# A change to a kernel

A Trainium2 kernel in Tile. Each change is traced through the code before it is run; then its result is given, and at the end why.

## The inputs

From the reference program:

~~~python
D_MODEL = 1024
BATCH = 1
SEQ = 2048
DEPTH = 1
CTX_LEN = 256
GRID_W = 64
M_HEADS = 4
M_DK = 128
M_DV = 128
M_QK = M_HEADS * M_DK
M_WIDTH = M_HEADS * M_DV
M_CHUNK = 128
CONV_K = 3
G_HEADS = 4
G_DK = 64
G_DV = 128
G_QK = G_HEADS * G_DK
G_WIDTH = G_HEADS * G_DV
G_RANK = 16
G_TAU = 16.0
G_CHUNK = 64
MIX_WIDTH = M_WIDTH + G_WIDTH
IN_COLS = 2 * M_QK + 2 * M_WIDTH + 4 * M_HEADS + 2 * G_QK + 2 * G_WIDTH + 2 * G_RANK
D_FF = ((8 * D_MODEL // 3 + 255) // 256) * 256
EPS = 1e-6
NEG = -1e30
kernel_name = "hymba_mlstm_gla_prefix_block"
_drawn_inputs = setup_inputs
def setup_inputs(seed: int = 0) -> dict:
    key = jax.random.key(seed)
    ks = jax.random.split(key, 24)
    f32 = jnp.float32
    D = D_MODEL
    def nrm(k, shape, s):
        return s * jax.random.normal(k, shape, f32)
    fb = jnp.linspace(3.0, 6.0, M_HEADS, dtype=f32)
    zb = jnp.zeros((M_HEADS,), f32)
    m_gate_base = jnp.concatenate([zb, fb, zb, fb])
    return {
        "x": nrm(ks[0], (BATCH, SEQ, D), 1.0),
        "c": nrm(ks[1], (BATCH, D), 1.0),
        "ctx": nrm(ks[2], (BATCH, CTX_LEN, D), 1.0),
        "c_ctx": nrm(ks[3], (D,), 1.0),
        "w_ada": nrm(ks[4], (DEPTH, D, 6 * D), 0.5 * D ** -0.5),
        "b_ada": nrm(ks[5], (DEPTH, 6 * D), 0.01),
        "g_mix": 1.0 + nrm(ks[6], (DEPTH, D), 0.02),
        "w_in": nrm(ks[7], (DEPTH, D, IN_COLS), D ** -0.5),
        "conv_w": nrm(ks[8], (DEPTH, CONV_K, CONV_K, 2 * M_QK), 1.0 / CONV_K),
        "m_gate_b": m_gate_base + nrm(ks[9], (DEPTH, 4 * M_HEADS), 0.1),
        "m_norm_g": 1.0 + nrm(ks[10], (DEPTH, M_WIDTH), 0.02),
        "g_gate_w": nrm(ks[11], (DEPTH, 2, G_RANK, G_QK), G_RANK ** -0.5),
        "g_gate_b": nrm(ks[12], (DEPTH, 2, G_QK), 0.01),
        "g_norm_g": 1.0 + nrm(ks[13], (DEPTH, G_WIDTH), 0.02),
        "w_out": nrm(ks[14], (DEPTH, MIX_WIDTH, D), MIX_WIDTH ** -0.5),
        "g_ffn": 1.0 + nrm(ks[15], (DEPTH, D), 0.02),
        "w_gu": nrm(ks[16], (DEPTH, D, 2 * D_FF), D ** -0.5),
        "w_down": nrm(ks[17], (DEPTH, D_FF, D), D_FF ** -0.5),
        "g_final": 1.0 + nrm(ks[18], (D,), 0.02),
    }
def setup_inputs(seed=0):
    import zlib
    import numpy as np
    out = dict(_drawn_inputs(seed))
    spreads = {}
    factors = {'ctx': 4.968,
     'c_ctx': 5.06,
     'b_ada': 4.703,
     'g_mix': 8.0,
     'm_norm_g': 64.0,
     'g_gate_w': 2.753,
     'g_gate_b': 64.0,
     'g_norm_g': 8.0,
     'g_ffn': 8.0,
     'g_final': 8.153,
     'conv_w': 5.372}
    for name, (base, spread) in spreads.items():
        noise = np.random.default_rng([zlib.crc32(name.encode()), seed]).standard_normal(out[name].shape)
        drawn = base * np.exp(spread * noise) if base else spread * noise
        out[name] = __import__('jax').numpy.asarray(drawn.astype(out[name].dtype))
    for name, factor in factors.items():
        out[name] = (out[name] * factor).astype(out[name].dtype)
    return out
~~~

## The kernel

This version passes the check below. Parts that the changes do not touch are left out, as marked.

~~~python
import math
from contextlib import ExitStack
import numpy as np
import concourse.bass as bass
import concourse.tile as tile
from concourse import mybir
from concourse._compat import with_exitstack
F32 = mybir.dt.float32
F32R = mybir.dt.float32r
U8 = mybir.dt.uint8
AF = mybir.ActivationFunctionType
ALU = mybir.AluOpType
P = 128
D = 1024
KT = 8
T = 2048
TCX = 256
NB = 4
BT = 512
NH = 4
DFF = 2816
FT = 22
FPARTS = [2, 4, 4, 4, 4, 4]
NEG = -1e30
EPS = 1e-6
DKS = 128.0 ** -0.5
LEVELS = [64, 32, 16, 8, 4, 2, 1]
RATE1 = 2
RATE2 = 1
C_BADA, C_GMIX, C_GFFN, C_GFIN, C_MN, C_GN, C_CONV, C_GGB, C_MGB, C_C, NPC = (
    0, 48, 56, 64, 72, 76, 80, 152, 156, 157, 173)
def unit_cols():
    r = np.arange
    u = {}
    for h in range(NH):
        u["q", h] = r(h * 128, h * 128 + 128)
        u["k", h] = r(512 + h * 128, 512 + h * 128 + 128)
        u["v", h] = r(1024 + h * 128, 1024 + h * 128 + 128)
        u["o", h] = r(1536 + h * 128, 1536 + h * 128 + 128)
        u["kq", h] = np.concatenate([r(2320 + h * 64, 2320 + h * 64 + 64), r(2064 + h * 64, 2064 + h * 64 + 64)])
        u["gv", h] = r(2576 + h * 128, 2576 + h * 128 + 128)
        u["gr", h] = r(3088 + h * 128, 3088 + h * 128 + 128)
    return u
UNIT_KEYS = [(n, h) for n in ("q", "k", "v", "o", "kq", "gv", "gr") for h in range(NH)]
UIDX = {k: i for i, k in enumerate(UNIT_KEYS)}
GATE_COLS = np.concatenate([np.arange(3600, 3632), np.arange(2048, 2052), np.arange(2056, 2060),
                            np.arange(2052, 2056), np.arange(2060, 2064)])
def pack(i):
    def units(w, cols):
        return np.ascontiguousarray(w[:, cols].reshape(KT, P, len(cols)).transpose(1, 0, 2))
    w_in = i["w_in"][0]
    uc = unit_cols()
    o = {}
    o["xT"] = i["x"][0].reshape(NB, BT, KT, P).transpose(0, 2, 3, 1)
    o["ctxT"] = i["ctx"][0].reshape(TCX, KT, P).transpose(1, 2, 0)
    o["win"] = np.stack([units(w_in, uc[k]) for k in UNIT_KEYS])
    o["wgate"] = units(w_in, GATE_COLS)
    o["wada0"] = i["w_ada"][0][:, :2 * D].reshape(KT, P, 2 * D)
    o["wada"] = np.stack([units(i["w_ada"][0], np.arange(u * P, u * P + P)) for u in range(16, 48)])
# ... lines 60 to 63 left out
    for n in FPARTS:
        blk = i["w_down"][0][f0 * P:(f0 + n) * P].reshape(n, P, KT, P)
        blk = blk.transpose(1, 2, 0, 3).reshape(P, n, KT, P).transpose(1, 0, 2, 3)
        wd.append(blk)
        f0 += n
    o["wdown"] = np.concatenate(wd)
    pc = np.zeros((P, NPC), np.float32)
    def col(c0, v):
        pc[:, c0:c0 + v.size // P] = v.reshape(-1, P).T
    col(C_BADA, i["b_ada"][0])
    col(C_GMIX, i["g_mix"][0])
# ... lines 75 to 78 left out
    cw = i["conv_w"][0].reshape(9, KT, P)
    pc[:, C_CONV:C_CONV + 72] = cw.transpose(2, 1, 0).reshape(P, 72)
    gb = i["g_gate_b"][0].reshape(2, NH, 64)
    pc[:64, C_GGB:C_GGB + 4] = gb[0].T
    pc[64:, C_GGB:C_GGB + 4] = gb[1].T
    mb = i["m_gate_b"][0]
    pc[32:48, C_MGB] = np.concatenate([mb[0:4], mb[8:12], mb[4:8], mb[12:16]])
    pc[:, C_C:C_C + 16] = np.stack([i["c"][0], i["c_ctx"]]).reshape(2, KT, P).transpose(2, 1, 0).reshape(P, 16)
    o["pc"] = pc
    gw = i["g_gate_w"][0]
    w2 = np.zeros((32, NH, P), np.float32)
    w2[:16, :, :64] = gw[0].reshape(16, NH, 64)
    w2[16:, :, 64:] = gw[1].reshape(16, NH, 64)
    o["w2"] = w2
    s = np.arange(P)
    o["ident"] = np.eye(P, dtype=np.float32)
    mneg = np.zeros((P, 2, P), np.float32)
    mneg[:, 0][s[:, None] > s[None]] = NEG
    mneg[:, 1][s[:, None] < s[None]] = NEG
    o["mneg"] = mneg
    lm = np.zeros((P, len(LEVELS), P), np.float32)
    for li, h in enumerate(LEVELS):
        lm[:, li] = (s[:, None] // h) == (s[None] // h)
    o["lmask"] = lm.reshape(P, len(LEVELS) * P)
    rm = np.ones((P, BT), np.float32)
    rm[:, ::P] = 0
    o["rmask"] = rm
    return {k: np.ascontiguousarray(v) for k, v in o.items()}
IN_SHAPES = dict(
    xT=(NB, KT, P, BT), ctxT=(KT, P, TCX), win=(28, P, KT, P), wgate=(P, KT, 48), wada0=(KT, P, 2 * D), wada=(32, P, KT, P),
    wout=(KT, P, KT, P), wgu=(2 * FT, P, KT, P), wdown=(FT, P, KT, P), pc=(P, NPC), w2=(32, NH, P),
    ident=(P, P), mneg=(P, 2, P), lmask=(P, len(LEVELS) * 128), rmask=(P, BT))
@with_exitstack
def block_kernel(ctx: ExitStack, tc: tile.TileContext, I, out, dbg=None, upto=99):
    nc = tc.nc
    V, G, S, PE = nc.vector, nc.gpsimd, nc.scalar, nc.tensor
    def dma(o, i):
        return nc.sync.dma_start(o, i)
    const = ctx.enter_context(tc.tile_pool(name="const", bufs=1))
    act = ctx.enter_context(tc.tile_pool(name="act", bufs=4))
    wp = ctx.enter_context(tc.tile_pool(name="wp", bufs=2))
    sp = ctx.enter_context(tc.tile_pool(name="sp", bufs=2))
    gen = ctx.enter_context(tc.tile_pool(name="gen", bufs=1))
    sm = ctx.enter_context(tc.tile_pool(name="sm", bufs=6))
    dr = ctx.enter_context(tc.tile_pool(name="dr", bufs=1, space=bass.MemoryType.DRAM))
    pmm = ctx.enter_context(tc.tile_pool(name="pmm", bufs=3, space=bass.MemoryType.PSUM))
    pps = ctx.enter_context(tc.tile_pool(name="pps", bufs=5, space=bass.MemoryType.PSUM))
    early_ctx = ExitStack()
    early = early_ctx.enter_context(tc.tile_pool(name="early", bufs=1))
    def ctile(shape, name, dt=F32, pool=const):
        return pool.tile(shape, dt, name=name)
    def alloc(tag, bufs):
        def f(shape=(P, BT), dt=F32):
            return gen.tile(list(shape), dt, name=tag, tag=tag, bufs=bufs)
        return f
    A_, B_, U_, M_ = alloc("ga", 5), alloc("gb", 5), alloc("gu", 4), alloc("gm", 4)
    def MM():
        return pmm.tile([P, BT], F32, name="mm")
    def PS(shape=(P, BT)):
        return pps.tile(list(shape), F32, name="ps")
    def small(n):
        return sm.tile([P, n], F32, name=f"sm{n}", tag=f"sm{n}")
    def dram(shape, name):
        return dr.tile(list(shape), F32, name=name)
    def loaded(name, shape, dt=F32, pool=const):
        t = ctile(shape, name, dt, pool)
        dma(t, I[name])
        return t
    def tb(b):
        return slice(b * BT, (b + 1) * BT)
    def cs(c):
        return slice(c * P, (c + 1) * P)
    pc = loaded("pc", [P, NPC])
    ident = loaded("ident", [P, P])
    cy = ctile([P, 16], "cy", pool=early)
    ct = ctile([P, 16], "ct", pool=early)
    V.tensor_scalar(cy, pc[:, C_C:C_C + 16], 0.5, None, ALU.mult)
    S.activation(ct, cy, AF.Tanh)
    csl = ctile([P, KT, 32], "csl", pool=early)
    G.memset(csl, 0.0)
    V.scalar_tensor_tensor(csl[:, :, 0:2], ct.rearrange("p (k c) -> p k c", c=2), 1.0,
                           cy.rearrange("p (k c) -> p k c", c=2), ALU.add, ALU.mult)
    cx1 = ctile([P, KT], "cx1")
    V.tensor_copy(cx1, csl[:, :, 0])
    ada = [act.tile([P, 4, 2 * D], F32, name="ada", tag="A") for _ in range(2)]
    for k in range(KT):
        dma(ada[k // 4][:, k % 4], I["wada0"][k])
    mrow = [PS() for _ in range(4)]
    for k in range(KT):
        for q in range(4):
            PE.matmul(mrow[q][0:32], csl[:, k], ada[k // 4][:, k % 4, q * BT:(q + 1) * BT], start=(k == 0), stop=(k == KT - 1))
    mrs = [M_() for _ in range(4)]
    for q in range(4):
        S.copy(mrs[q][0:32], mrow[q][0:32])
    modc = ctile([P, 48, 2], "modc")
    mps = PS()
    for u in range(16):
        PE.matmul(mps[:, 2 * u:2 * u + 2], mrs[u // 4][0:32, cs(u % 4)], ident[0:32, 0:2], start=True, stop=True)
    V.tensor_tensor(modc[:, 0:16], mps[:, 0:32].rearrange("p (u c) -> p u c", c=2),
                    pc[:, C_BADA:C_BADA + 16, None].broadcast_to([P, 16, 2]), ALU.add)
    a1 = ctile([P, 2, KT], "a1")
    b1 = ctile([P, 2, KT], "b1")
    for c in range(2):
        V.scalar_tensor_tensor(a1[:, c], modc[:, 8:16, c], 1.0, pc[:, C_GMIX:C_GMIX + 8], ALU.add, ALU.mult)
        V.tensor_copy(b1[:, c], modc[:, 0:8, c])
    ones = ctile([P, P], "ones")
# ... lines 185 to 187 left out
    convw = ctile([P, 72], "convw")
    V.tensor_scalar(convw, pc[:, C_CONV:C_CONV + 72], 0.5, None, ALU.mult)
    sgn = ctile([P, 1], "sgn")
    G.memset(sgn[0:64], 1.0 / 16)
# ... lines 192 to 195 left out
    ncol = ctile([P, 8], "ncol")
    V.tensor_scalar(ncol, pc[:, C_MN:C_MN + 8], 0.5, None, ALU.mult)
    d_kT = dram([NH, P, T], "d_kT")
    d_qT = dram([NH, P, T], "d_qT")
    d_v = dram([NH, NB, P, 4 * 129], "d_v")
    d_kq = dram([NH, P, T], "d_kq")
    d_gv = dram([NH, NB, P, BT], "d_gv")
    d_bt = dram([NH, P, T], "d_bt")
    d_btc = dram([NH, P, TCX], "d_btc")
    d_o = dram([8, P, T], "d_o")
    d_hn = dram([8, P, T], "d_hn")
    d_cf = dram([NH, P, 16, 129], "d_cf")
    d_cb = dram([NH, P, 16, 129], "d_cb")
    d_s = dram([NH, P, 16, P], "d_s")
    d_cf0 = dram([NH, P, 129], "d_cf0")
    d_s0 = dram([NH, P, P], "d_s0")
    d_zg = dram([16, T], "d_zg")
    d_zgc = dram([16, TCX], "d_zgc")
    d_nm = dram([P, P], "d_nm")
    d_bg = dram([2, P], "d_bg")
    d_mp = dram([2, P], "d_mp")
    def load_w(src, n=P):
        st = sp.tile([P, KT, n], F32, name="st", tag="st")
        dma(st, src)
        w = wp.tile([P, 2, KT, n], F32R, name="w", tag="w")
        S.copy(w[:, 0], st)
        G.tensor_tensor(w[:, 1], st, w[:, 0].bitcast(F32), ALU.subtract)
        return w
    def proj(w, h, n, m=P):
        ps = MM()
        o = ps[0:m, 0:n]
        for k in range(KT):
            PE.matmul(o, w[:, 0, k], h[:, k, 0], start=(k == 0), stop=False)
            PE.matmul(o, w[:, 0, k], h[:, k, 1], start=False, stop=False)
            PE.matmul(o, w[:, 1, k], h[:, k, 0], start=False, stop=(k == KT - 1))
        return o
    def rms_bc(sq_of, n, al):
        acc = al()
        for k in range(KT):
            if k == 0:
                S.activation(acc[:, :n], sq_of(0), AF.Square)
            else:
                t = al()
                S.activation(t[:, :n], sq_of(k), AF.Square)
                V.tensor_tensor(acc[:, :n], acc[:, :n], t[:, :n], ALU.add)
        nj = n // P
        ps = PS()
        for j in range(nj):
            PE.matmul(ps[:, 2 * j:2 * j + 2], acc[:, cs(j)], ones[:, 0:2], start=True, stop=True)
        r = small(4)
        V.tensor_scalar(r[:, :nj], ps[:, 0:2 * nj:2], 1.0 / D, EPS, ALU.mult, ALU.add)
        G.tensor_tensor(r[:, :nj], r[:, :nj], mhalf[:, :nj], ALU.pow)
        dg = al()
        for j in range(nj):
            V.tensor_scalar(dg[:, cs(j)], ident, r[:, j:j + 1], None, ALU.mult)
        bc = PS()
        PE.matmul(bc[:, :n], ones, dg[:, :n], start=True, stop=True)
        return bc
    def norm_mod(xs, n, Ac, Bc, h, al):
        bc = rms_bc(lambda k: xs[k][:, :n], n, al)
        for k in range(KT):
            t = al()
            V.scalar_tensor_tensor(t[:, :n], xs[k][:, :n], Ac[:, k:k + 1], bc[:, :n], ALU.mult, ALU.mult)
            S.activation(h[:, k, 0], t[:, :n], AF.Identity, bias=Bc[:, k:k + 1])
            V.scalar_tensor_tensor(h[:, k, 1], t[:, :n], Bc[:, k:k + 1], h[:, k, 0].bitcast(F32), ALU.add, ALU.subtract)
    hc = act.tile([P, KT, 2, TCX], F32R, name="hc", tag="A")
    cxv = []
    for k in range(4):
        v = U_().rearrange("p (a n) -> p a n", a=2)
        dma(v, I["ctxT"][2 * k:2 * k + 2].rearrange("k p n -> p k n"))
        cxv += [v[:, 0], v[:, 1]]
    norm_mod(cxv, TCX, a1[:, 1], b1[:, 1], hc, B_)
    mneg = loaded("mneg", [P, 2, P])
    lmask = ctile([P, len(LEVELS) * P], "lmask", U8)
    lst = sp.tile([P, KT, P], F32, name="st", tag="st").rearrange("p a b -> p (a b)")[:, :len(LEVELS) * P]
    dma(lst, I["lmask"])
    G.tensor_copy(lmask, lst)
    rmask = loaded("rmask", [P, BT], pool=early)
    w2 = loaded("w2", [32, NH, P], pool=early)
    zr = [ctile([P, 2, 4, 64], f"zr{i}") for i in range(2)]
    for t in zr:
        G.memset(t[0:64, 0], 0.0)
        G.memset(t[64:128, 1], 0.0)
    hT = []
    def make_h(b):
        h = act.tile([P, KT, 2, BT], F32R, name="hT", tag="A")
        xs = []
        for k in range(KT):
            t = A_() if k % 2 else U_()
            dma(t, I["xT"][b, k])
            xs.append(t)
        norm_mod(xs, BT, a1[:, 0], b1[:, 0], h, B_)
        hT.append(h)
    def bt_scan(glr, n, h, al):
        ps = PS()
        PE.matmul(ps[:, :n], w2[:, h], glr, start=True, stop=True)
        t = al()
        bias = pc[:, C_GGB + h:C_GGB + h + 1]
        S.activation(t[:, :n], ps[:, :n], AF.Abs, bias=bias)
        S.activation(t[:, :n], t[:, :n], AF.Exp, scale=-1.0)
        S.activation(t[:, :n], t[:, :n], AF.Ln, bias=1.0)
        m = al()
        V.tensor_scalar(m[:, :n], ps[:, :n], bias, 0.0, ALU.add, ALU.min)
        G.tensor_tensor(m[0:64, :n], m[0:64, :n], t[0:64, :n], ALU.subtract)
        G.tensor_tensor(m[64:128, :n], t[64:128, :n], m[64:128, :n], ALU.subtract)
        bt = al()
        V.tensor_tensor_scan(bt[0:64, :n], rmask[0:64, :n], m[0:64, :n], 0.0, ALU.mult, ALU.add)
        V.tensor_tensor_scan(bt[64:128, :n][:, ::-1], rmask[64:128, :n], m[64:128, :n][:, ::-1], 0.0, ALU.mult, ALU.add)
        return bt
    def to_tok(src, n):
        ps = PS()
        for j in range(n // P):
            PE.transpose(ps[:, cs(j)], src[:, cs(j)], ident)
        return ps
    def silu2(y, t, out_):
        S.activation(t, y, AF.Tanh)
        V.scalar_tensor_tensor(out_, t, 1.0, y, ALU.add, ALU.mult)
    def v_aug(src, n, t):
        ps = to_tok(src, n)
        nch = n // P
        tv = t[:, 0:nch * 129].rearrange("p (c e) -> p c e", e=129)
        S.copy(tv[:, :, 0:P], ps[:, :n].rearrange("p (c e) -> p c e", e=P))
        G.memset(tv[:, :, P:P + 1], 1.0)
        return tv
    def gla_kpp(kk, bt, n):
        nch = n // P
        e = B_()
        ev = e[:, :n].rearrange("p (c t) -> p c t", t=P)
        bv = bt[:, :n].rearrange("p (c t) -> p c t", t=P)
        G.tensor_tensor(ev[0:64], bv[0:64, :, P - 1:P].broadcast_to([64, nch, P]), bv[0:64], ALU.subtract)
        G.tensor_tensor(ev[64:128], bv[64:128], bv[64:128, :, 0:1].broadcast_to([64, nch, P]), ALU.subtract)
        S.activation(e[:, :n], e[:, :n], AF.Exp, scale=1.0 / 16)
        G.tensor_tensor(e[:, :n], e[:, :n], kk[:, :n], ALU.mult)
        dec = small(4)
        S.activation(dec[0:64, :nch], bv[0:64, :, P - 1], AF.Exp, scale=1.0 / 16)
        S.activation(dec[64:128, :nch], bv[64:128, :, 0], AF.Exp, scale=-1.0 / 16)
        ps = to_tok(e, n)
        kt = B_()
        S.copy(kt[:, :n], ps[:, :n])
        return kt, dec
    def logsig(f, n):
        t = B_()
        S.activation(t[:, :n], f[:, :n], AF.Abs)
        S.activation(t[:, :n], t[:, :n], AF.Exp, scale=-1.0)
        S.activation(t[:, :n], t[:, :n], AF.Ln, bias=1.0)
        V.scalar_tensor_tensor(t[:, :n], f[:, :n], 0.0, t[:, :n], ALU.min, ALU.subtract)
        return t
    def scan2(o, i, n, op, init):
        on = ones[:, 0:1].broadcast_to([P, n])
        V.tensor_tensor_scan(o[0:64, :n], on[0:64], i[0:64, :n], init, ALU.mult, op)
        V.tensor_tensor_scan(o[64:128, :n][:, ::-1], on[64:128], i[64:128, :n][:, ::-1], init, ALU.mult, op)
    queue = []
    def run_bg(n):
        while n > 0 and queue:
            try:
                next(queue[0])
                n -= 1
            except StopIteration:
                queue.pop(0)
    def gate_rows(z, n, zrow):
        zs = M_()
        S.copy(zs[0:32, :n], z[0:32])
        S.activation(zs[32:48, :n], z[32:48], AF.Identity, bias=pc[32:48, C_MGB:C_MGB + 1])
        dma(zrow, zs[32:48, :n])
        return zs
    wg = load_w(I["wgate"], 48)
    zs = gate_rows(proj(wg, hc, TCX, 48), TCX, d_zgc)
    for h in range(NH):
        bt = bt_scan(zs[0:32, :TCX], TCX, h, B_)
        dma(d_btc[h], bt[:, :TCX])
    mctx = ctile([P, 1], "mctx")
    wsc = ctile([P, 2, 2, 4], "wsc", pool=early)
    def ctx_gates():
        ic = A_()
        fc = A_()
        G.memset(ic[:, :TCX], 0.0)
        G.memset(fc[:, :TCX], 0.0)
        dma(ic[0:4, :TCX], d_zgc[0:4])
        dma(ic[64:68, :TCX], d_zgc[4:8])
        dma(fc[0:4, :TCX], d_zgc[8:12])
        dma(fc[64:68, :TCX], d_zgc[12:16])
        lf = logsig(fc, TCX)
        bc_ = B_()
        scan2(bc_, lf, TCX, ALU.add, 0.0)
        gcx = B_()
        V.tensor_tensor(gcx[:, :TCX], ic[:, :TCX], bc_[:, :TCX], ALU.subtract)
        gmx = ctile([P, 1], "gmx", pool=early)
        V.tensor_reduce(gmx, gcx[:, :TCX], mybir.AxisListType.X, ALU.max)
        V.tensor_tensor(mctx[0:64], gmx[0:64], bc_[0:64, TCX - 1:TCX], ALU.add)
        V.tensor_tensor(mctx[64:128], gmx[64:128], bc_[64:128, 0:1], ALU.add)
        V.tensor_scalar(gcx[:, :TCX], gcx[:, :TCX], gmx, None, ALU.subtract)
        S.activation(gcx[:, :TCX], gcx[:, :TCX], AF.Exp)
        ps = to_tok(gcx, TCX)
        V.tensor_scalar(wsc, ps[:, :TCX].rearrange("p (a d r) -> p a d r", a=2, d=2)[:, :, :, 0:4], DKS, None, ALU.mult)
    ctx_gates()
    make_h(0)
    def conv_ctx(ps, ci):
        y = M_()
        u = M_()
        S.copy(u[:, :TCX], ps)
        cwc = lambda t: convw[:, ci * 9 + t:ci * 9 + t + 1]
        V.tensor_scalar(y[:, :TCX], u[:, :TCX], cwc(4), None, ALU.mult)
        V.scalar_tensor_tensor(y[:, 1:TCX], u[:, 0:TCX - 1], cwc(3), y[:, 1:TCX], ALU.mult, ALU.add)
        V.scalar_tensor_tensor(y[:, 0:TCX - 1], u[:, 1:TCX], cwc(5), y[:, 0:TCX - 1], ALU.mult, ALU.add)
        silu2(y[:, :TCX], u[:, :TCX], u[:, :TCX])
        return u
    for h in range(NH):
        z = proj(load_w(I["win"][UIDX["gv", h]]), hc, TCX)
        t = M_()
        S.copy(t[:, :TCX], z)
        ps = to_tok(t, TCX)
        gv = A_()
        S.copy(gv[:, :TCX], ps[:, :TCX])
        z = proj(load_w(I["win"][UIDX["kq", h]]), hc, TCX)
        kk = A_()
        S.copy(kk[0:64, :TCX], z[0:64])
        S.copy(kk[64:128, :TCX], z[0:64])
        bt = A_()
        dma(bt[:, :TCX], d_btc[h])
        kt, dec = gla_kpp(kk, bt, TCX)
        ps = PS()
        for a in range(2):
            PE.matmul(ps[:, cs(a)], kt[:, cs(a)], gv[:, cs(a)], start=True, stop=True)
        s0 = B_()
        S.copy(s0[:, 0:256], ps[:, 0:256])
        V.scalar_tensor_tensor(s0[0:64, 256:384], s0[0:64, 0:128], dec[0:64, 1:2], s0[0:64, 128:256], ALU.mult, ALU.add)
        V.scalar_tensor_tensor(s0[64:128, 256:384], s0[64:128, 128:256], dec[64:128, 0:1], s0[64:128, 0:128], ALU.mult, ALU.add)
        dma(d_s0[h], s0[:, 256:384])
        dma(d_s[h, 64:128, 15], s0[64:128, 256:384])
    make_h(1)
    for h in range(NH):
        z = proj(load_w(I["win"][UIDX["v", h]]), hc, TCX)
        t = M_()
        S.copy(t[:, :TCX], z)
        va = v_aug(t, TCX, A_([P, 4 * 129]))
        z = proj(load_w(I["win"][UIDX["k", h]]), hc, TCX)
        kc = conv_ctx(z, 4 + h)
        ps = to_tok(kc, TCX)
        kt = B_()
        S.copy(kt[:, :TCX], ps[:, :TCX])
        ci = U_([P, 2, 129])
        for d in range(2):
            wv = B_([P, 2, 129])
            for a in range(2):
                V.tensor_scalar(wv[:, a], va[:, a], wsc[:, a, d, h:h + 1], None, ALU.mult)
            ps = PS()
            for a in range(2):
                PE.matmul(ps[:, 0:129], kt[:, cs(a)], wv[:, a], start=(a == 0), stop=(a == 1))
            S.copy(ci[:, d], ps[:, 0:129])
        dma(d_cf0[h], ci[:, 0])
        dma(d_cb[h, :, 15], ci[:, 1])
    for b in range(2, NB):
        make_h(b)
    wg = load_w(I["wgate"], 48)
    for b in range(NB):
        zs = gate_rows(proj(wg, hT[b], BT, 48), BT, d_zg[:, tb(b)])
        for h in range(NH):
            bt = bt_scan(zs[0:32], BT, h, B_)
            dma(d_bt[h, :, tb(b)], bt)
    gT = ctile([P, P], "gT")
    wsT = ctile([P, P], "wsT")
    flT = ctile([P, P], "flT")
    mpb = ctile([P, P], "mpb")
    mlb = ctile([P, P], "mlb", pool=early)
    wcb = ctile([P, P], "wcb")
    def m_tables():
        ir = A_()
        fr = A_()
        dma(ir[:, :P], d_zg[0:8].rearrange("r (c t) -> (r c) t", t=P))
        dma(fr[:, :P], d_zg[8:16].rearrange("r (c t) -> (r c) t", t=P))
        lf = logsig(fr, P)
        br = B_()
        scan2(br, lf, P, ALU.add, 0.0)
        gr = B_()
        V.tensor_tensor(gr[:, :P], ir[:, :P], br[:, :P], ALU.subtract)
        cm = B_()
        scan2(cm, gr, P, ALU.max, NEG)
        bg = small(4)
        for (d, e) in ((0, P - 1), (1, 0)):
            s_ = slice(64 * d, 64 * d + 64)
            V.tensor_copy(bg[s_, 0:1], br[s_, e:e + 1])
            V.tensor_copy(bg[s_, 1:2], cm[s_, e:e + 1])
        dma(d_bg.rearrange("j r -> r j"), bg[:, 0:2])
        BR = ctile([68, 2, 16], "BR", pool=early)
        dma(BR[0:4], d_bg[:, 0:64].rearrange("j (h c) -> h j c", c=16))
        dma(BR[64:68], d_bg[:, 64:128].rearrange("j (h c) -> h j c", c=16))
        mst = ctile([68, 17], "mst", pool=early)
        mm = ctile([68, 2, 16], "mm2", pool=early)
        V.tensor_copy(mst[0:4, 0:1], mctx[0:4])
        V.tensor_copy(mst[64:68, 16:17], mctx[64:68])
        V.tensor_tensor_scan(mst[0:4, 1:17], BR[0:4, 1], BR[0:4, 0], mctx[0:4], ALU.max, ALU.add)
        V.tensor_tensor_scan(mst[64:68, 0:16][:, ::-1], BR[64:68, 1][:, ::-1], BR[64:68, 0][:, ::-1], mctx[64:68],
                             ALU.max, ALU.add)
        for s_, o in ((slice(0, 4), 0), (slice(64, 68), 1)):
            V.tensor_copy(mm[s_, 0], mst[s_, o:o + 16])
            V.tensor_tensor(mm[s_, 1], mst[s_, o:o + 16], BR[s_, 1], ALU.max)
            dma(d_mp[:, 64 * o:64 * o + 64].rearrange("j (h c) -> h j c", c=16), mm[s_])
        mpc = small(4)
        dma(mpc[:, 0:2], d_mp.rearrange("j r -> r j"))
        dma(mpb, d_mp[0:1].broadcast_to([P, P]))
        dma(mlb, d_mp[1:2].broadcast_to([P, P]))
        Mr = B_()
        V.tensor_scalar(Mr[:, :P], cm[:, :P], mpc[:, 0:1], None, ALU.max)
        V.tensor_scalar(Mr[:, P:2 * P], Mr[:, :P], -1.0, None, ALU.mult)
        dma(d_nm, Mr[:, P:2 * P])
        V.tensor_tensor(Mr[:, 2 * P:3 * P], Mr[:, :P], br[:, :P], ALU.add)
        ps = PS()
        PE.transpose(ps[:, 0:P], gr[:, :P], ident)
        PE.transpose(ps[:, P:2 * P], Mr[:, 2 * P:3 * P], ident)
        V.tensor_copy(gT, ps[:, 0:P])
        S.activation(flT, ps[:, P:2 * P], AF.Exp, scale=-1.0)
        V.tensor_tensor(wsT, gT, mlb, ALU.subtract)
        S.activation(wsT, wsT, AF.Exp)
        V.tensor_scalar(wsT, wsT, DKS, None, ALU.mult)
        V.tensor_tensor(wcb, mpb, mlb, ALU.subtract)
        S.activation(wcb, wcb, AF.Exp)
    m_tables()
    early_ctx.close()
    pads = ctx.enter_context(tc.tile_pool(name="pads", bufs=1))
    def tok_unit(kind, h):
        w = load_w(I["win"][UIDX[kind, h]])
        for b in range(NB):
            z = proj(w, hT[b], BT)
            t = M_()
            S.copy(t, z)
            o = M_([P, 4 * 129])
            if kind == "v":
                v_aug(t, BT, o)
                dma(d_v[h, b], o)
            else:
                ps = to_tok(t, BT)
                S.copy(o[:, :BT], ps)
                dma(d_gv[h, b], o[:, :BT])
            yield
    def conv_unit(kind, h):
        w = load_w(I["win"][UIDX[kind, h]])
        ci = h if kind == "q" else 4 + h
        dst = d_qT if kind == "q" else d_kT
        pt, ys = {}, {}
        def pad(b):
            if b not in pt:
                pt[b] = pads.tile([P, 10, 64], F32, name="pad", tag="pad", bufs=3)
            return pt[b]
        def conv(b):
            y, p = ys[b], pt[b]
            yv = y.rearrange("p (r c) -> p r c", c=64)
            for dy in range(3):
                for dx in range(3):
                    if dy == 1 and dx == 1:
                        continue
                    r0 = 1 if (b == 0 and dy == 0) else 0
                    r1 = 7 if (b == NB - 1 and dy == 2) else 8
                    c0, c1 = max(0, 1 - dx), min(64, 65 - dx)
                    o = yv[:, r0:r1, c0:c1]
                    cc = ci * 9 + dy * 3 + dx
                    V.scalar_tensor_tensor(o, p[:, r0 + dy:r1 + dy, c0 + dx - 1:c1 + dx - 1], convw[:, cc:cc + 1], o,
                                           ALU.mult, ALU.add)
            t = M_()
            silu2(y, t, t)
            dma(dst[h, :, tb(b)], t)
        for b in range(NB):
            z = proj(w, hT[b], BT)
            zv = z.rearrange("p (r c) -> p r c", c=64)
            p = pad(b)
            S.copy(p[:, 1:9], zv)
            y = M_()
            S.activation(y, z, AF.Copy, scale=convw[:, ci * 9 + 4:ci * 9 + 5])
            ys[b] = y
            if b + 1 < NB:
                G.tensor_copy(pad(b + 1)[:, 0], p[:, 8])
            if b > 0:
                G.tensor_copy(pad(b - 1)[:, 9], p[:, 1])
                conv(b - 1)
            if b == NB - 1:
                conv(b)
            yield
    def kq_unit(h):
        w = load_w(I["win"][UIDX["kq", h]])
        for b in range(NB):
            z = proj(w, hT[b], BT)
            kq = M_()
            S.activation(kq, z, AF.Copy, scale=kqs)
            dma(d_kq[h, :, tb(b)], kq)
            yield
    def gate_unit(kind, h):
        w = load_w(I["win"][UIDX[kind, h]])
        i = h if kind == "o" else 4 + h
        for b in range(NB):
            z = proj(w, hT[b], BT)
            t = M_()
            S.activation(t, z, AF.Tanh, scale=0.5)
            if kind == "gr":
                V.scalar_tensor_tensor(t, t, 1.0, z, ALU.add, ALU.mult)
            dma(d_o[i, :, tb(b)], t)
            yield
    def state_m(h):
        st = {}
        def cf_tile(b):
            if b not in st:
                st[b] = A_([P, 4, 129])
            return st[b]
        dma(cf_tile(0)[:, 0], d_cf0[h])
        xb = {}
        for b in range(NB):
            kT = A_()
            dma(kT, d_kT[h, :, tb(b)])
            va = A_([P, 4, 129])
            dma(va.rearrange("p c e -> p (c e)"), d_v[h, b])
            ps = to_tok(kT, BT)
            kt = B_()
            S.copy(kt, ps)
            cf = cf_tile(b)
            xb[b] = U_([P, 4, 129])
            wvs = []
            for d in range(2):
                r0 = d * 64 + h * 16 + 4 * b
                wv = B_([P, 4, 129])
                G.tensor_tensor(wv, va, wsT[:, r0:r0 + 4, None].broadcast_to([P, 4, 129]), ALU.mult)
                wvs.append(wv)
            yield
            for c in range(4):
# ... lines 617 to 642 left out
        def sf_tile(b):
            if b not in sf:
                sf[b] = B_([P, 4, P])
            return sf[b]
# ... lines 647 to 670 left out
        pt = A_()
# ... lines 672 to 691 left out
        ps = to_tok(hs, BT)
        S.activation(junk, ps, AF.Copy, scale=ncol[:, i:i + 1])
        dma(d_hn[i, :, tb(b)], junk)
        yield
    def scan_m(h, b):
        kT, qT, va = A_(), A_(), A_([P, 4, 129])
# ... lines 698 to 704 left out
        for d in range(2):
# ... lines 706 to 708 left out
            C = U_([P, 4, 129])
# ... lines 710 to 740 left out
        KK, QQ, bt, gv, st = A_(), A_(), A_(), A_(), U_()
# ... lines 742 to 773 left out
        ps = PS()
# ... lines 775 to 779 left out
        S.activation(e, bt, AF.Exp, scale=sgn)
# ... lines 781 to 789 left out
    def ada_rest(u):
        st = sp.tile([P, KT, P], F32, name="st", tag="st")
        dma(st, I["wada"][u - 16])
        G.tensor_tensor(st, st, cx1[:, :, None].broadcast_to([P, KT, P]), ALU.mult)
        G.tensor_tensor(st[:, 0:4], st[:, 0:4], st[:, 4:8], ALU.add)
        G.tensor_tensor(st[:, 0:2], st[:, 0:2], st[:, 2:4], ALU.add)
        G.tensor_tensor(st[:, 0], st[:, 0], st[:, 1], ALU.add)
        ps = PS()
        PE.matmul(ps[:, 0:2], st[:, 0], ones[:, 0:2], start=True, stop=True)
        V.tensor_scalar(modc[:, u], ps[:, 0:2], pc[:, C_BADA + u:C_BADA + u + 1], None, ALU.add)
    PAIRS = [(0, 1), (2, 3)]
    ada_todo = list(range(16, 48))
    nstep = [0]
    def drive(gens, rate):
        for g in gens:
            for _ in g:
                nstep[0] += 1
                if nstep[0] % 3 == 0 and ada_todo:
                    ada_rest(ada_todo.pop(0))
                run_bg(rate)
# ... lines 810 to 812 left out
        queue.extend(scan_g(h, b) for b in PAIRS[0])
# ... lines 814 to 817 left out
        queue.extend(scan_m(h, b) for b in PAIRS[0])
# ... lines 819 to 827 left out
    def mix_prep(b):
        m = act.tile([P, KT, 2, BT], F32R, name="mix", tag="A")
# ... lines 830 to 841 left out
    def sweep2(pr, rate):
        mixes = [mix_prep(b) for b in pr]
        x1 = act.tile([P, 2, KT, BT], F32, name="x1", tag="A")
        h2 = []
        for j, b in enumerate(pr):
# ... lines 847 to 853 left out
            h = act.tile([P, KT, 2, BT], F32R, name="h2", tag="A")
            norm_mod([x1[:, j, k] for k in range(KT)], BT, a2, b2, h, M_)
            h2.append(h)
        ff = act.tile([P, 4, 2, 2, BT], F32R, name="ff", tag="A")
# ... lines 858 to 893 left out
    def final(x1, pr):
        for j, b in enumerate(pr):
            bc = rms_bc(lambda k: x1[:, j, k], BT, M_)
            for k in range(KT):
                t = M_()
                V.scalar_tensor_tensor(t, x1[:, j, k], pc[:, C_GFIN + k:C_GFIN + k + 1], bc, ALU.mult, ALU.mult)
                dma(out[b, k], t)
    queue.extend(f(h, b) for b in PAIRS[1] for h in range(NH) for f in (scan_g, scan_m))
# ... lines 902 to 910 left out
def kernel(**inputs):
# ... lines 912 to 915 left out
    I = {k: nc.dram_tensor(f"in_{k}_dram", v.shape, mybir.dt.from_np(v.dtype), kind="ExternalInput").ap()
         for k, v in arrays.items()}
    out = nc.dram_tensor("out_0_dram", (NB, KT, P, BT), F32, kind="ExternalOutput").ap()
# ... lines 919 to 924 left out
~~~

## The check

Each version is built for the chip and then run in the instruction-level simulator with its race detector on. The run must end, and the outputs must be finite and agree with the reference within bounds. A version can fail by a data race, a semaphore race, a deadlock, NaN or inf, wrong values, a read of memory that it has not written, or a refusal by the build. The simulator fills memory that was never written with NaN and refuses most reads of bytes that still belong to an earlier tile. Tile gives a tile its slot at its first write; tiles of one tag take their slots in the order in which the code first writes them, while other ready work may be reordered; a deadlock over slots is found when the kernel is built.

## Change 1, to the kernel above

~~~diff
--- before.py
+++ after.py
@@ -123,8 +123,7 @@
     dr = ctx.enter_context(tc.tile_pool(name="dr", bufs=1, space=bass.MemoryType.DRAM))
     pmm = ctx.enter_context(tc.tile_pool(name="pmm", bufs=3, space=bass.MemoryType.PSUM))
     pps = ctx.enter_context(tc.tile_pool(name="pps", bufs=5, space=bass.MemoryType.PSUM))
-    early_ctx = ExitStack()
-    early = early_ctx.enter_context(tc.tile_pool(name="early", bufs=1))
+    pads = ctx.enter_context(tc.tile_pool(name="pads", bufs=1))
     def ctile(shape, name, dt=F32, pool=const):
         return pool.tile(shape, dt, name=name)
     def alloc(tag, bufs):
@@ -150,11 +149,11 @@
         return slice(c * P, (c + 1) * P)
     pc = loaded("pc", [P, NPC])
     ident = loaded("ident", [P, P])
-    cy = ctile([P, 16], "cy", pool=early)
-    ct = ctile([P, 16], "ct", pool=early)
+    cy = ctile([P, 16], "cy")
+    ct = ctile([P, 16], "ct")
     V.tensor_scalar(cy, pc[:, C_C:C_C + 16], 0.5, None, ALU.mult)
     S.activation(ct, cy, AF.Tanh)
-    csl = ctile([P, KT, 32], "csl", pool=early)
+    csl = U_()[:, 0:KT * 32].rearrange("p (k c) -> p k c", c=32)
     G.memset(csl, 0.0)
     V.scalar_tensor_tensor(csl[:, :, 0:2], ct.rearrange("p (k c) -> p k c", c=2), 1.0,
                            cy.rearrange("p (k c) -> p k c", c=2), ALU.add, ALU.mult)
@@ -210,6 +209,12 @@
     d_cf0 = dram([NH, P, 129], "d_cf0")
     d_s0 = dram([NH, P, P], "d_s0")
     d_zg = dram([16, T], "d_zg")
+    d_glr = dram([32, T], "d_glr")
+    d_glrc = dram([32, TCX], "d_glrc")
+    d_kqc = dram([NH, 64, TCX], "d_kqc")
+    d_gvc = dram([NH, P, TCX], "d_gvc")
+    d_kc = dram([NH, P, TCX], "d_kc")
+    d_vc = dram([NH, P, 2 * 129], "d_vc")
     d_zgc = dram([16, TCX], "d_zgc")
     d_nm = dram([P, P], "d_nm")
     d_bg = dram([2, P], "d_bg")
@@ -270,38 +275,50 @@
     lst = sp.tile([P, KT, P], F32, name="st", tag="st").rearrange("p a b -> p (a b)")[:, :len(LEVELS) * P]
     dma(lst, I["lmask"])
     G.tensor_copy(lmask, lst)
-    rmask = loaded("rmask", [P, BT], pool=early)
-    w2 = loaded("w2", [32, NH, P], pool=early)
+    rmask = U_()
+    dma(rmask, I["rmask"])
+    w2t = U_()
+    w2 = w2t[0:32].rearrange("p (h m) -> p h m", h=NH)
+    dma(w2, I["w2"])
     zr = [ctile([P, 2, 4, 64], f"zr{i}") for i in range(2)]
     for t in zr:
         G.memset(t[0:64, 0], 0.0)
         G.memset(t[64:128, 1], 0.0)
+    def pad_tile():
+        return pads.tile([P, 10, 64], F32, name="pad", tag="pad", bufs=3)
     hT = []
     def make_h(b):
         h = act.tile([P, KT, 2, BT], F32R, name="hT", tag="A")
         xs = []
         for k in range(KT):
-            t = A_() if k % 2 else U_()
+            t = A_() if k < 5 else pad_tile()[:, 0:8].rearrange("p r c -> p (r c)")
             dma(t, I["xT"][b, k])
             xs.append(t)
         norm_mod(xs, BT, a1[:, 0], b1[:, 0], h, B_)
         hT.append(h)
-    def bt_scan(glr, n, h, al):
-        ps = PS()
-        PE.matmul(ps[:, :n], w2[:, h], glr, start=True, stop=True)
-        t = al()
-        bias = pc[:, C_GGB + h:C_GGB + h + 1]
-        S.activation(t[:, :n], ps[:, :n], AF.Abs, bias=bias)
-        S.activation(t[:, :n], t[:, :n], AF.Exp, scale=-1.0)
-        S.activation(t[:, :n], t[:, :n], AF.Ln, bias=1.0)
-        m = al()
-        V.tensor_scalar(m[:, :n], ps[:, :n], bias, 0.0, ALU.add, ALU.min)
-        G.tensor_tensor(m[0:64, :n], m[0:64, :n], t[0:64, :n], ALU.subtract)
-        G.tensor_tensor(m[64:128, :n], t[64:128, :n], m[64:128, :n], ALU.subtract)
-        bt = al()
-        V.tensor_tensor_scan(bt[0:64, :n], rmask[0:64, :n], m[0:64, :n], 0.0, ALU.mult, ALU.add)
-        V.tensor_tensor_scan(bt[64:128, :n][:, ::-1], rmask[64:128, :n], m[64:128, :n][:, ::-1], 0.0, ALU.mult, ALU.add)
-        return bt
+    def bt_scan(glr, n, dst):
+        ms, ts = [], []
+        for h in range(NH):
+            ps = PS()
+            PE.matmul(ps[:, :n], w2[:, h], glr, start=True, stop=True)
+            t, m = B_(), B_() if h == 0 else A_()
+            bias = pc[:, C_GGB + h:C_GGB + h + 1]
+            S.activation(t[:, :n], ps[:, :n], AF.Abs, bias=bias)
+            S.activation(t[:, :n], t[:, :n], AF.Exp, scale=-1.0)
+            V.tensor_scalar(m[:, :n], ps[:, :n], bias, 0.0, ALU.add, ALU.min)
+            ms.append(m)
+            ts.append(t)
+        yield
+        for h in range(NH):
+            t, m = ts[h], ms[h]
+            S.activation(t[:, :n], t[:, :n], AF.Ln, bias=1.0)
+            G.tensor_tensor(t[0:64, :n], m[0:64, :n], t[0:64, :n], ALU.subtract)
+            G.tensor_tensor(t[64:128, :n], t[64:128, :n], m[64:128, :n], ALU.subtract)
+            V.tensor_tensor_scan(m[0:64, :n], rmask[0:64, :n], t[0:64, :n], 0.0, ALU.mult, ALU.add)
+            V.tensor_tensor_scan(m[64:128, :n][:, ::-1], rmask[64:128, :n], t[64:128, :n][:, ::-1], 0.0, ALU.mult, ALU.add)
+            dma(dst(h), m[:, :n])
+            if h % 2:
+                yield
     def to_tok(src, n):
         ps = PS()
         for j in range(n // P):
@@ -352,19 +369,18 @@
                 n -= 1
             except StopIteration:
                 queue.pop(0)
-    def gate_rows(z, n, zrow):
+    def gate_rows(z, n, zrow, lrow):
         zs = M_()
         S.copy(zs[0:32, :n], z[0:32])
         S.activation(zs[32:48, :n], z[32:48], AF.Identity, bias=pc[32:48, C_MGB:C_MGB + 1])
         dma(zrow, zs[32:48, :n])
-        return zs
-    wg = load_w(I["wgate"], 48)
-    zs = gate_rows(proj(wg, hc, TCX, 48), TCX, d_zgc)
-    for h in range(NH):
-        bt = bt_scan(zs[0:32, :TCX], TCX, h, B_)
-        dma(d_btc[h], bt[:, :TCX])
+        dma(lrow, zs[0:32, :n])
+    def bt_task(src, n, dst):
+        g = A_()
+        dma(g[0:32, :n], src)
+        yield from bt_scan(g[0:32, :n], n, dst)
     mctx = ctile([P, 1], "mctx")
-    wsc = ctile([P, 2, 2, 4], "wsc", pool=early)
+    wsc = ctile([P, 2, 2, 4], "wsc")
     def ctx_gates():
         ic = A_()
         fc = A_()
@@ -379,16 +395,53 @@
         scan2(bc_, lf, TCX, ALU.add, 0.0)
         gcx = B_()
         V.tensor_tensor(gcx[:, :TCX], ic[:, :TCX], bc_[:, :TCX], ALU.subtract)
-        gmx = ctile([P, 1], "gmx", pool=early)
+        gmx = ctile([P, 1], "gmx")
         V.tensor_reduce(gmx, gcx[:, :TCX], mybir.AxisListType.X, ALU.max)
         V.tensor_tensor(mctx[0:64], gmx[0:64], bc_[0:64, TCX - 1:TCX], ALU.add)
         V.tensor_tensor(mctx[64:128], gmx[64:128], bc_[64:128, 0:1], ALU.add)
         V.tensor_scalar(gcx[:, :TCX], gcx[:, :TCX], gmx, None, ALU.subtract)
         S.activation(gcx[:, :TCX], gcx[:, :TCX], AF.Exp)
+        yield
         ps = to_tok(gcx, TCX)
         V.tensor_scalar(wsc, ps[:, :TCX].rearrange("p (a d r) -> p a d r", a=2, d=2)[:, :, :, 0:4], DKS, None, ALU.mult)
-    ctx_gates()
-    make_h(0)
+        yield
+    def ctx_state_g(h):
+        kk, bt, gv = A_(), A_(), A_()
+        for i in range(2):
+            dma(kk[64 * i:64 * i + 64, :TCX], d_kqc[h])
+        dma(bt[:, :TCX], d_btc[h])
+        dma(gv[:, :TCX], d_gvc[h])
+        kt, dec = gla_kpp(kk, bt, TCX)
+        yield
+        ps = PS()
+        for a in range(2):
+            PE.matmul(ps[:, cs(a)], kt[:, cs(a)], gv[:, cs(a)], start=True, stop=True)
+        s0 = B_()
+        S.copy(s0[:, 0:256], ps[:, 0:256])
+        V.scalar_tensor_tensor(s0[0:64, 256:384], s0[0:64, 0:128], dec[0:64, 1:2], s0[0:64, 128:256], ALU.mult, ALU.add)
+        V.scalar_tensor_tensor(s0[64:128, 256:384], s0[64:128, 128:256], dec[64:128, 0:1], s0[64:128, 0:128], ALU.mult, ALU.add)
+        dma(d_s0[h], s0[:, 256:384])
+        dma(d_s[h, 64:128, 15], s0[64:128, 256:384])
+        yield
+    def ctx_state_m(h):
+        kc, vt = A_(), A_([P, 2, 129])
+        dma(kc[:, :TCX], d_kc[h])
+        dma(vt.rearrange("p a e -> p (a e)"), d_vc[h])
+        ps = to_tok(kc, TCX)
+        kt = B_()
+        S.copy(kt[:, :TCX], ps[:, :TCX])
+        ci = B_([P, 2, 129])
+        for d in range(2):
+            wv = B_([P, 2, 129])
+            for a in range(2):
+                V.tensor_scalar(wv[:, a], vt[:, a], wsc[:, a, d, h:h + 1], None, ALU.mult)
+            ps = PS()
+            for a in range(2):
+                PE.matmul(ps[:, 0:129], kt[:, cs(a)], wv[:, a], start=(a == 0), stop=(a == 1))
+            S.copy(ci[:, d], ps[:, 0:129])
+        dma(d_cf0[h], ci[:, 0])
+        dma(d_cb[h, :, 15], ci[:, 1])
+        yield
     def conv_ctx(ps, ci):
         y = M_()
         u = M_()
@@ -399,64 +452,41 @@
         V.scalar_tensor_tensor(y[:, 0:TCX - 1], u[:, 1:TCX], cwc(5), y[:, 0:TCX - 1], ALU.mult, ALU.add)
         silu2(y[:, :TCX], u[:, :TCX], u[:, :TCX])
         return u
+    gate_rows(proj(load_w(I["wgate"], 48), hc, TCX, 48), TCX, d_zgc, d_glrc)
+    make_h(0)
     for h in range(NH):
         z = proj(load_w(I["win"][UIDX["gv", h]]), hc, TCX)
         t = M_()
         S.copy(t[:, :TCX], z)
         ps = to_tok(t, TCX)
-        gv = A_()
-        S.copy(gv[:, :TCX], ps[:, :TCX])
+        V.tensor_copy(t[:, :TCX], ps[:, :TCX])
+        dma(d_gvc[h], t[:, :TCX])
         z = proj(load_w(I["win"][UIDX["kq", h]]), hc, TCX)
-        kk = A_()
-        S.copy(kk[0:64, :TCX], z[0:64])
-        S.copy(kk[64:128, :TCX], z[0:64])
-        bt = A_()
-        dma(bt[:, :TCX], d_btc[h])
-        kt, dec = gla_kpp(kk, bt, TCX)
-        ps = PS()
-        for a in range(2):
-            PE.matmul(ps[:, cs(a)], kt[:, cs(a)], gv[:, cs(a)], start=True, stop=True)
-        s0 = B_()
-        S.copy(s0[:, 0:256], ps[:, 0:256])
-        V.scalar_tensor_tensor(s0[0:64, 256:384], s0[0:64, 0:128], dec[0:64, 1:2], s0[0:64, 128:256], ALU.mult, ALU.add)
-        V.scalar_tensor_tensor(s0[64:128, 256:384], s0[64:128, 128:256], dec[64:128, 0:1], s0[64:128, 0:128], ALU.mult, ALU.add)
-        dma(d_s0[h], s0[:, 256:384])
-        dma(d_s[h, 64:128, 15], s0[64:128, 256:384])
-    make_h(1)
+        t = M_()
+        S.copy(t[0:64, :TCX], z[0:64])
+        dma(d_kqc[h], t[0:64, :TCX])
+        if h == 2:
+            make_h(1)
     for h in range(NH):
         z = proj(load_w(I["win"][UIDX["v", h]]), hc, TCX)
         t = M_()
         S.copy(t[:, :TCX], z)
-        va = v_aug(t, TCX, A_([P, 4 * 129]))
+        o = M_([P, 2 * 129])
+        v_aug(t, TCX, o)
+        dma(d_vc[h], o)
         z = proj(load_w(I["win"][UIDX["k", h]]), hc, TCX)
         kc = conv_ctx(z, 4 + h)
-        ps = to_tok(kc, TCX)
-        kt = B_()
-        S.copy(kt[:, :TCX], ps[:, :TCX])
-        ci = U_([P, 2, 129])
-        for d in range(2):
-            wv = B_([P, 2, 129])
-            for a in range(2):
-                V.tensor_scalar(wv[:, a], va[:, a], wsc[:, a, d, h:h + 1], None, ALU.mult)
-            ps = PS()
-            for a in range(2):
-                PE.matmul(ps[:, 0:129], kt[:, cs(a)], wv[:, a], start=(a == 0), stop=(a == 1))
-            S.copy(ci[:, d], ps[:, 0:129])
-        dma(d_cf0[h], ci[:, 0])
-        dma(d_cb[h, :, 15], ci[:, 1])
-    for b in range(2, NB):
-        make_h(b)
+        dma(d_kc[h], kc[:, :TCX])
+        if h == 1:
+            make_h(2)
+    make_h(3)
     wg = load_w(I["wgate"], 48)
     for b in range(NB):
-        zs = gate_rows(proj(wg, hT[b], BT, 48), BT, d_zg[:, tb(b)])
-        for h in range(NH):
-            bt = bt_scan(zs[0:32], BT, h, B_)
-            dma(d_bt[h, :, tb(b)], bt)
+        gate_rows(proj(wg, hT[b], BT, 48), BT, d_zg[:, tb(b)], d_glr[:, tb(b)])
     gT = ctile([P, P], "gT")
     wsT = ctile([P, P], "wsT")
     flT = ctile([P, P], "flT")
     mpb = ctile([P, P], "mpb")
-    mlb = ctile([P, P], "mlb", pool=early)
     wcb = ctile([P, P], "wcb")
     def m_tables():
         ir = A_()
@@ -476,11 +506,13 @@
             V.tensor_copy(bg[s_, 0:1], br[s_, e:e + 1])
             V.tensor_copy(bg[s_, 1:2], cm[s_, e:e + 1])
         dma(d_bg.rearrange("j r -> r j"), bg[:, 0:2])
-        BR = ctile([68, 2, 16], "BR", pool=early)
+        mt = B_()
+        mlb = mt[:, 0:P]
+        BR = mt[0:68, P:P + 32].rearrange("p (j c) -> p j c", c=16)
+        mst = mt[0:68, P + 32:P + 49]
+        mm = mt[0:68, P + 64:P + 96].rearrange("p (j c) -> p j c", c=16)
         dma(BR[0:4], d_bg[:, 0:64].rearrange("j (h c) -> h j c", c=16))
         dma(BR[64:68], d_bg[:, 64:128].rearrange("j (h c) -> h j c", c=16))
-        mst = ctile([68, 17], "mst", pool=early)
-        mm = ctile([68, 2, 16], "mm2", pool=early)
         V.tensor_copy(mst[0:4, 0:1], mctx[0:4])
         V.tensor_copy(mst[64:68, 16:17], mctx[64:68])
         V.tensor_tensor_scan(mst[0:4, 1:17], BR[0:4, 1], BR[0:4, 0], mctx[0:4], ALU.max, ALU.add)
@@ -509,9 +541,14 @@
         V.tensor_scalar(wsT, wsT, DKS, None, ALU.mult)
         V.tensor_tensor(wcb, mpb, mlb, ALU.subtract)
         S.activation(wcb, wcb, AF.Exp)
-    m_tables()
-    early_ctx.close()
-    pads = ctx.enter_context(tc.tile_pool(name="pads", bufs=1))
+        yield
+    queue.append(bt_task(d_glrc, TCX, lambda h: d_btc[h]))
+    queue.append(ctx_gates())
+    for b in range(NB):
+        queue.append(bt_task(d_glr[:, tb(b)], BT, lambda h, b=b: d_bt[h, :, tb(b)]))
+    queue.extend(ctx_state_g(h) for h in range(NH))
+    queue.append(m_tables())
+    queue.extend(ctx_state_m(h) for h in range(NH))
     def tok_unit(kind, h):
         w = load_w(I["win"][UIDX[kind, h]])
         for b in range(NB):
@@ -534,7 +571,7 @@
         pt, ys = {}, {}
         def pad(b):
             if b not in pt:
-                pt[b] = pads.tile([P, 10, 64], F32, name="pad", tag="pad", bufs=3)
+                pt[b] = pad_tile()
             return pt[b]
         def conv(b):
             y, p = ys[b], pt[b]
~~~

### Trace

1. The hunks in the diff's order.
 - The pool `early` goes, and `pads` is opened at the start.
 - `cy`, `ct`, `wsc`, `gmx` move to `const`. `csl`, `rmask`, `w2` become tiles of tag `gu` (4 slots).
 - Six DRAM tensors are added: `d_glr`, `d_glrc`, `d_kqc`, `d_gvc`, `d_kc`, `d_vc`.
 - `make_h` takes five `ga` tiles and three `pad` tiles.
 - `bt_scan` becomes a generator over four heads. `gate_rows` stores its low-rank rows to DRAM.
 - `ctx_gates`, `m_tables` and the context states become queued generators.
 - The small tables of `m_tables` become columns of one `gb` tile, `mt`.
 - `conv_unit` calls `pad_tile()`.

2. Space, as the total is near the limit. Per partition:
 - `act` 4 × 32768 = 131072; `wp` 2 × 8192 = 16384; `sp` 2 × 4096 = 8192.
 - `gen` has 18 slots of 4·129·4 = 2064, padded to 2080: 37440.
 - `sm4` 6 × 32 = 192; `pads` 3 × 2560 = 7680.
 - `const`, from names printed or used, is about 11360 before the change. The moved tiles add 64+64+64+32 = 224.
 
 The sum is 212544 against about 208 KiB. The old `early` held 6208 bytes, less than the 7680 of `pads` that followed it, so the old peak was already the `pads` phase. Real growth is therefore 224 bytes. Unseen `small(n)` tags in omitted lines could use the roughly 300 left, so a risk stays here without a demonstrated overflow.

3. `csl = U_()[:, 0:KT * 32]` is 256 columns of 512. The memset covers them before the `csl[:, :, 0:2]` write. Its readers are `cx1` and the `mrow` matmuls. The four `cxv` tiles come next in `gu`; the fourth waits only for those readers, which need nothing of `cxv`. This wait ends.

4. `rmask` and `w2t` are `gu` tiles six and seven. They enter once `norm_mod(cxv, ...)` has read its inputs, which does not use either of them. They then hold two slots until the last `bt_task`. Could a later `U_()` wait on them while they wait on it? `make_h` no longer calls `U_`, the new context generators use only A and B, and the printed units use M and pads. `state_m` has `xb[b] = U_([P, 4, 129])`. Its place in `drive` or `queue` is omitted, but anything appended to `queue` comes after the bt tasks, because `run_bg` always advances `queue[0]`.

5. `make_h`: k = 0..4 take five `ga` slots, k = 5, 6, 7 take three `pad` slots. All eight stay live until `norm_mod` has made its second pass. Tag counts are 5 and 3, an exact fit. `norm_mod` draws temporaries from `B_`, not A. The view `[:, 0:8]` is 8·64 = 512 contiguous floats. The next `make_h` waits for reads that need no new A or pad tile.

6. Large `act` tiles: `ada` two, `hc`, `hT0` fill four slots. `hT1` and `hT2` replace the two `ada` tiles after the `mrow` matmuls. `hT3` needs `hc` gone; `make_h(3)` stands after both context loops, whose last reader is `proj(..."k", 3...)`. No reader of `hc` follows.

7. `bt_scan`: `t, m = B_(), B_() if h == 0 else A_()` parses as a pair. Heads 0..3 give four `t` plus one `m` in B, which is 5 of 5. A holds `g` and three `m`, 4 of 5. The `t` and `m` tiles live across the yield. Foreground code there is `tok_unit`, `conv_unit`, `kq_unit`, `gate_unit` or `ada_rest`; these use M, pad, `st`, `w` and PSUM. The second half allocates nothing, so slots drain head by head. Each PSUM tile is read by Abs and by the min before the yield.

8. The arithmetic of `bt_scan`: for rows 0:64 `t = m - t`, for 64:128 `t = t - m`, then the scan writes `m` from `t`. The old code formed the same differences in `m` and scanned into a third tile. `m` is no longer an input of the scan, so writing it is safe in value. Scan inputs `rmask` and `t` start in the same quadrant for each half. `dst(h)` gets 128 rows by n; `b=b` binds the block.

9. Who writes the DRAM rows? `gate_rows` writes `d_zgc`, `d_glrc`, and later `d_zg`, `d_glr` for every b, before any generator starts. `d_btc` comes from the first queued task, before `ctx_state_g`. `mctx` and `wsc` come from `ctx_gates`, before `m_tables` and `ctx_state_m`. `d_gvc`, `d_kqc`, `d_vc`, `d_kc` are written for h = 0..3 in the loops. The Trainium skill's DMA page says two DMAs are not ordered by queue, only by a completion wait. These are tracked pool tiles of `dr`, so each read gets that wait.

10. Shapes: `d_kqc[h]` is 64 × 256 and feeds both halves of `kk`, as the two old copies did. `o = M_([P, 2 * 129])` is filled by `v_aug` (256 values and two ones), matching `d_vc[h]` and `vt`. `V.tensor_copy(t[:, :TCX], ps...)` overwrites `t` after its transposes, whose result it reads. VectorE may read PSUM. Tag `gm` peaks at `t`, `o`, `y`, `u` = 4.

11. `ctx_state_m` uses B for `kt`, `ci` and two `wv`: 4 of 5. `ctx_state_g` uses `e`, `kt`, `s0`. `ctx_gates` uses `lf`, `bc_`, `gcx`, plus two A tiles. All fit.

12. `m_tables` draws six B tiles: `lf`, `br`, `gr`, `cm`, `mt`, `Mr`. `lf` is last read by `scan2(br...)`, so when `Mr` is first written the live ones are `br`, `gr`, `cm`, `mt`. That makes five. In `mt`, `mlb` is 0–127, `BR` 128–159, `mst` 160–176, `mm` 192–223; no overlap. Each is written before use on rows 0:4 and 64:68, and `mlb` over all rows by its broadcast DMA.

13. Would state generators see unwritten `d_cf0` or `d_s`? The new queue holds 15 bt steps, 2, 8, 1 and 4, 30 in all, against `RATE1 = 2` per foreground step. A state generator queued behind them reads later. The placement lines (810–827) are omitted, so this is not settled on the page, but nothing printed contradicts it.

14. The finding: no printed line gives a failure. The riskiest new access is the long-lived `rmask`/`w2t` pair in `gu`. It is closed by `next(queue[0])`, which finishes every `bt_task` before later queued users of `U_`. What stays open is the tight space total and the hidden driver order. The forecast is a pass.

Verdict before the run: it passes the check (chance of passing: 82 in 100).

### Result

The version passed the check.

## Why change 1 passed

A near version deadlocked:

~~~text
DeadlockException: Deadlock detected!
Tile ga_354 (needed by I-355, InstDMACopy from kernel.py::116) is waiting for a slot of tag 'ga' (without tag= or offset=, a tile's tag is its name) of pool 'gen' (bufs=5); all of that tag's slots are held by ga_344, ga_346, ga_348, ga_350, ga_352.
Tile gm_794 (needed by I-795, InstTensorCopy from kernel.py::464) is waiting for a slot of tag 'gm' (without tag= or offset=, a tile's tag is its name) of pool 'gen' (bufs=4); all of that tag's slots are held by gm_460, gm_530, gm_600, gm_757.
[cut]
~~~

From that version to this one:

~~~diff
--- before.py
+++ after.py
@@ -285,4 +285,6 @@
         G.memset(t[0:64, 0], 0.0)
         G.memset(t[64:128, 1], 0.0)
+    def pad_tile():
+        return pads.tile([P, 10, 64], F32, name="pad", tag="pad", bufs=3)
     hT = []
     def make_h(b):
@@ -290,5 +292,5 @@
         xs = []
         for k in range(KT):
-            t = A_()
+            t = A_() if k < 5 else pad_tile()[:, 0:8].rearrange("p r c -> p (r c)")
             dma(t, I["xT"][b, k])
             xs.append(t)
@@ -570,5 +572,5 @@
         def pad(b):
             if b not in pt:
-                pt[b] = pads.tile([P, 10, 64], F32, name="pad", tag="pad", bufs=3)
+                pt[b] = pad_tile()
             return pt[b]
         def conv(b):
~~~

The easiest place to break was the input tiles of `make_h`. `norm_mod` reads every `xs[k]` twice: once in `rms_bc` for the squares, and again in the loop that multiplies by `bc`. `bc` depends on all eight squares, so all eight tiles must be held together.

The line `t = A_() if k < 5 else pad_tile()[:, 0:8].rearrange("p r c -> p (r c)")` gives k = 0 to 4 the five slots of `ga`, and k = 5, 6, 7 the three slots of `pad`. That is an exact fit.

The near version wrote `t = A_()` for all eight. Its message shows `ga_354`, needed by a DMA copy, waiting while `ga_344`, `ga_346`, `ga_348`, `ga_350` and `ga_352` hold all five slots. Six tile numbers two apart, the last needed by a DMA copy, fit the run of `A_()` and `dma` calls in `make_h`, so this is its sixth input tile; that it is the first `make_h` is likely. None of the five can be released before the second pass, and that pass needs the sixth. The waiting `gm_794` is likely a consequence.

The kernel before the change used `A_() if k % 2 else U_()`, four tiles in each tag. The new code keeps two `gu` slots for `rmask` and `w2t`, so that split would no longer fit. The rule on slots comes from the code's `bufs` counts and the message.

On a chip. No chip run of this version is shown, and a pass in the simulator leaves that open.

The trace in hindsight. Step 5 decided it: eight inputs live until the second pass, "Tag counts are 5 and 3, an exact fit". Recounting gives the same numbers: 212544 bytes of about 208 KiB in step 2, five live B tiles in step 12, 30 queue steps in step 13. Step 14 names the `rmask`/`w2t` pair as riskiest, while the near version broke at the tiles of step 5. Step 2 left unseen `small(n)` tags open, and step 13 rested on left-out driver lines; the pass settles both for the build and the simulator. Step 4 also leaned on the omitted placement of `state_m`.

To carry over. When a change moves long-lived tiles into a shared tag or re-tags a group of loads, count how many tiles a two-pass consumer such as `norm_mod` holds at once, and compare that count per tag with `bufs`.
